# A change to a kernel

A Trainium2 kernel in Tile for eight cores. Each change is traced through the code before it is run; then its result is given, and at the end why.

## The inputs

From the reference program:

~~~python
D_MODEL = 1024
BATCH = 1
SEQ = 512
DEPTH = 2
CHUNK = 64
EXPAND = 2
D_INNER = EXPAND * D_MODEL
POOL_WINDOWS = (2, 4, 8, 16)
N_POOL_GROUPS = len(POOL_WINDOWS)
POOL_GROUP = D_INNER // N_POOL_GROUPS
HGRN_HEAD_DIM = 128
HGRN_HEADS = D_INNER // HGRN_HEAD_DIM
N_MIXERS = 2
N_POOL_LAYERS = (DEPTH + 1) // 2
N_HGRN_LAYERS = DEPTH // 2
EPS = 1e-6
kernel_name = "hybrid_pool_hgrn2_stream_encoder"
_drawn_inputs = setup_float32
def setup_float32(seed: int = 0) -> dict:
    key = jax.random.key(0)
    ks = jax.random.split(key, 12)
    f32 = jnp.float32
    x = jax.random.normal(ks[0], (BATCH, SEQ, D_MODEL), f32)
    norm_g = 1.0 + 0.05 * jax.random.normal(ks[1], (DEPTH, D_MODEL), f32)
    pool_w_in = jax.random.normal(ks[2], (N_POOL_LAYERS, D_MODEL, 2 * D_INNER), f32) * D_MODEL ** -0.5
    pool_w_grp = jax.random.normal(ks[3], (N_POOL_LAYERS, N_POOL_GROUPS, POOL_GROUP, POOL_GROUP), f32) * POOL_GROUP ** -0.5
    pool_scale = 1.0 + 0.1 * jax.random.normal(ks[4], (N_POOL_LAYERS, D_INNER), f32)
    pool_w_out = jax.random.normal(ks[5], (N_POOL_LAYERS, D_INNER, D_MODEL), f32) * D_INNER ** -0.5
    hgrn_w_in = jax.random.normal(ks[6], (N_HGRN_LAYERS, D_MODEL, 4 * D_INNER), f32) * D_MODEL ** -0.5
    hgrn_lower_bounds = 0.5 * jax.random.normal(ks[7], (DEPTH, D_INNER), f32)
    hgrn_norm_g = 1.0 + 0.05 * jax.random.normal(ks[8], (N_HGRN_LAYERS, D_INNER), f32)
    hgrn_w_out = jax.random.normal(ks[9], (N_HGRN_LAYERS, D_INNER, D_MODEL), f32) * D_INNER ** -0.5
    final_g = 1.0 + 0.05 * jax.random.normal(ks[10], (D_MODEL,), f32)
    return {"x": x, "norm_g": norm_g, "pool_w_in": pool_w_in, "pool_w_grp": pool_w_grp,
            "pool_scale": pool_scale, "pool_w_out": pool_w_out, "hgrn_w_in": hgrn_w_in,
            "hgrn_lower_bounds": hgrn_lower_bounds, "hgrn_norm_g": hgrn_norm_g,
            "hgrn_w_out": hgrn_w_out, "final_g": final_g}
def setup_float32(seed=0):
    import zlib
    import numpy as np
    out = dict(_drawn_inputs(seed))
    spreads = {}
    factors = {}
    for name, (base, spread) in spreads.items():
        noise = np.random.default_rng([zlib.crc32(name.encode()), seed]).standard_normal(out[name].shape)
        drawn = base * np.exp(spread * noise) if base else spread * noise
        out[name] = __import__('jax').numpy.asarray(drawn.astype(out[name].dtype))
    for name, factor in factors.items():
        out[name] = (out[name] * factor).astype(out[name].dtype)
    return out
def setup_inputs():
    return {k: jnp.asarray(v).astype(jnp.bfloat16) for k, v in setup_float32(0).items()}
~~~

## The kernel

This version passes the check below.

~~~python
import numpy as np
import ml_dtypes
import concourse.bass as bass
from concourse import mybir
A = mybir.ActivationFunctionType
O = mybir.AluOpType
F = mybir.dt.float32
B = mybir.dt.bfloat16
U8 = mybir.dt.uint8
EPS = 1e-6
GROUPS = [list(range(8))]
LB_FLOOR = 2.0 ** -15
def input_shard_spec():
    quad = ("core_a", "core_b")
    octo = ("core_a", "core_b", "hbm")
    return {
        "pool_w_grp": (None, quad, None, None),
        "pool_w_out": (None, quad, None),
        "pool_scale": (None, quad),
        "hgrn_lower_bounds": (None, octo),
        "hgrn_norm_g": (None, octo),
    }
def _pool_tables():
    tab = np.zeros((8, 128, 544), np.float32)
    for core in range(8):
        g, th = core // 2, core % 2
        w = 2 << g
        for t in range(2):
            for i in range(128):
                pos = t * 256 + th * 128 + i
                cnt = float(min(pos + 1, w))
                tab[core, i, t * 256 + i] = 1.0
                tab[core, i, t * 256 + 128 + i] -= 1.0
                for back in range(min(pos + 1, w)):
                    s = i - back
                    if s >= 0:
                        tab[core, s, t * 256 + 128 + i] += 1.0 / cnt
                    else:
                        tab[core, t * 32 + 32 + s, 512 + t * 16 + i] += 1.0 / cnt
    return (tab * 32.0).astype(ml_dtypes.bfloat16)
def _statics():
    st = np.zeros((128, 480), np.float32)
    pi = np.arange(128)
    st[:, 0:128] = np.eye(128)
    st[:, 128:256] = pi[:, None] % 32 == pi[None, :] % 32
    st[:, 256:384] = (pi[:, None] // 16 == pi[None, :] // 16) & (pi[:, None] <= pi[None, :])
    for r in range(8):
        for j in range(16):
            st[r * 16 + j, 384 + (r % 2) * 16 + j] = 1.0
    for t in range(2):
        for th in range(2):
            for j in range(16):
                st[(2 * t + th) * 16 + j, 416 + t * 32 + th * 16 + j] = 1.0
    return st.astype(ml_dtypes.bfloat16)
def kernel(tc, ins, outs):
    nc = tc.nc
    tab_d = nc.inline_tensor(_pool_tables(), name="pool_tab")
    st_d = nc.inline_tensor(_statics(), name="static_tab")
    with tc.sbuf_pool(name="w", bufs=1) as wp, tc.sbuf_pool(name="s", bufs=1) as sb, \
            tc.psum_pool(name="ps", bufs=8) as pp:
        with tc.manual_schedule():
            _body(tc, nc, ins, outs[0], tab_d, st_d, wp, sb, pp)
def _body(tc, nc, ins, out, tab_d, st_d, wp, sb, pp):
    sp, act, dve, pool, pe = nc.sync, nc.scalar, nc.vector, nc.gpsimd, nc.tensor
    def ps(dt=F):
        return pp.tile([128, 512 if dt == F else 1024], dt, name="ps", tag="ps")
    xt = [wp.tile([128, 1024], B, name=f"xt{t}") for t in range(2)]
    xh = wp.tile([128, 1024], B, name="xh")
    tab = wp.tile([128, 544], B, name="tab")
    rows = wp.tile([8, 128], B, name="rows")
    rows2 = wp.tile([10, 128], B, name="rows2")
    w_v = wp.tile([128, 8, 512], B, name="w_v", tag="w_v")
    w_g = wp.tile([128, 8, 512], B, name="w_g", tag="w_g")
    w_m = wp.tile([128, 4, 512], B, name="w_m", tag="w_m")
    w_o = wp.tile([128, 4, 1024], B, name="w_o")
    st = wp.tile([128, 480], B, name="st")
    xo = wp.tile([64, 1024], B, name="xo")
    g1q = wp.tile([128, 256], B, name="g1q")
    gfq = wp.tile([128, 256], B, name="gfq")
    w_h = wp.tile([128, 8, 1024], B, name="w_h")
    w_2 = wp.tile([128, 16, 1024], B, name="w_2")
    zeros = sb.tile([128, 512], B, name="zeros")
    xsum = sb.tile([128, 128], F, name="xsum")
    mask = sb.tile([128, 128], U8, name="mask")
    identf = sb.tile([128, 128], F, name="identf")
    dve.memset(zeros[:], 0.0)
    pool.memset(xh[64:128, :], 0.0)
    wm = ins["pool_w_grp"][0, 0].rearrange("(k p) c -> p k c", p=128)
    act.dma_start(out=xh[0:32, :], in_=ins["x"][0, 96:128, :])
    act.dma_start(out=w_m[:, 0:2, :], in_=wm[:, 0:2, :])
    pid = sp.partition_id()
    g_off = (pid // 2) * 512
    th_off = (pid % 2) * 128
    sp.dma_start(out=xt[0][:], in_=ins["x"][0, bass.ds(th_off, 128), :])
    sp.dma_start(out=tab[:], in_=tab_d[bass.ds(pid, 1), :, :].rearrange("o p f -> (o p) f"))
    sp.dma_start(out=xh[32:64, :], in_=ins["x"][0, bass.ds(th_off + 224, 32), :])
    sp.dma_start(out=xt[1][:], in_=ins["x"][0, bass.ds(th_off + 256, 128), :])
    act.dma_start(out=rows[:], in_=ins["norm_g"][0, :].rearrange("(k p) -> k p", p=128))
    wi = ins["pool_w_in"][0].rearrange("(k p) c -> p k c", p=128)
    for n in range(2):
        sp.dma_start(out=w_v[:, :, n * 256:n * 256 + 256], in_=wi[:, :, bass.ds(g_off + n * 256, 256)])
    for n in range(2):
        sp.dma_start(out=w_g[:, :, n * 256:n * 256 + 256], in_=wi[:, :, bass.ds(g_off + 2048 + n * 256, 256)])
    sp.dma_start(out=rows2[0:4, :], in_=ins["pool_scale"][0].rearrange("(k p) -> k p", p=128))
    sp.dma_start(out=rows2[4:8, :], in_=ins["hgrn_lower_bounds"].rearrange("l (h p) -> (l h) p", p=128))
    sp.dma_start(out=rows2[8:10, :], in_=ins["hgrn_norm_g"][0].rearrange("(h p) -> h p", p=128))
    sp.dma_start(out=w_m[:, 2:4, :], in_=wm[:, 2:4, :])
    wo = ins["pool_w_out"][0].rearrange("(k p) c -> p k c", p=128)
    for n in range(2):
        sp.dma_start(out=w_o[:, :, n * 512:n * 512 + 512], in_=wo[:, :, n * 512:n * 512 + 512])
    sp.dma_start(out=st[:], in_=st_d[:])
    sp.dma_start(out=xo[:], in_=ins["x"][0].rearrange("(T f) c -> T f c", T=4)[:, bass.ds(pid * 16, 16), :])
    for dst, src in ((g1q, ins["norm_g"][1]), (gfq, ins["final_g"])):
        sp.dma_start(out=dst[:], in_=src.rearrange("(q c) -> q c", q=4).unsqueeze(1).to_broadcast([4, 32, 256]))
    wh = ins["hgrn_w_in"][0].rearrange("(k p) c -> p k c", p=128)
    def load_wh(part):
        sp.dma_start(out=w_h[:, :, part * 256:part * 256 + 256],
                     in_=wh[:, :, bass.ds(pid * 256 + part * 2048, 256)])
    load_wh(1)
    load_wh(0)
    act.preload_act_table_set("silu_and_others")
    nhalf = sb.tile([128, 8], F, name="nhalf")
    pool.memset(nhalf[:], -0.5)
    def warm(n):
        if n:
            p = ps()
            for _ in range(n):
                pe.matmul(p[:], zeros[:, 0:128], zeros[:], start=True, stop=True)
    mk = lambda nm, shape, dt: [sb.tile(shape, dt, name=f"{nm}_{u}") for u in range(2)]
    bcum = mk("bcum", [128, 2, 257], F)
    yp = mk("yp", [128, 1024], B)
    yr = mk("yr", [128, 1024], B)
    hT = mk("hT", [128, 2, 16, 8], B)
    HT = mk("HT", [128, 2, 8, 16, 8], B)
    zs = mk("zs", [128, 8, 64], B)
    zr = mk("zr", [128, 8, 64], B)
    osb = mk("osb", [128, 256], B)
    oall = mk("oall", [32, 8, 1024], B)
    shared = [x[:] for x in (*yr, *HT, *zr, *oall)]
    with tc.collective(replica_groups=GROUPS, shared_outs=shared, sems=8) as cc:
        sems = list(cc.sems)
        def exchange(dst, dst_ap, src_ap, **pat):
            s = sems.pop(0)
            inc = cc.remote_dma_broadcast_einops(dst_ap, src_ap, remote_sem=s, **pat)
            cc.wait_inc(s, inc, acquire=[dst[:]])
        ss = sb.tile([128, 3], F, name="ss")
        sp2 = sb.tile([128, 4], F, name="sp2")
        sph = sb.tile([64, 2], F, name="sph")
        junk = sb.tile([128, 1024], B, name="junk")
        junk2 = sb.tile([128, 1024], B, name="junk2")
        r0 = sb.tile([128, 3], F, name="r0")
        cst = sb.tile([128, 18], F, name="cst")
        rr = sb.tile([128, 544], B, name="rr")
        XT = [sb.tile([128, 8, 2, 128], B, name=f"XT_{u}", tag=f"big{u}") for u in range(2)]
        c0, c1 = slice(0, 512), slice(512, 1024)
        def sq_dve(dst, x, n):
            dve.scalar_tensor_tensor(junk2[0:n, 0:x.shape[-1]], x, 1.0, x, O.mult, O.mult, accum_out=dst)
        def sq_act(dst, x, n):
            act.activation(junk[0:n, 0:x.shape[-1]], x, A.Square, accum_out=dst)
        def r_pow(i, lo, hi):
            pool.tensor_tensor(r0[lo:hi, i:i + 1], ss[lo:hi, i:i + 1], nhalf[lo:hi, 0:1], O.pow)
        sq_dve(sph[0:32, 0:1], xh[0:32, c0], 32)
        sq_act(sph[0:32, 1:2], xh[0:32, c1], 32)
        dve.scalar_tensor_tensor(ss[0:32, 0:1], sph[0:32, 0:1], 1024 * EPS, sph[0:32, 1:2], O.add, O.add)
        r_pow(0, 0, 32)
        sq_dve(sp2[:, 0:1], xt[0][:, c0], 128)
        sq_act(sp2[:, 1:2], xt[0][:, c1], 128)
        dve.scalar_tensor_tensor(ss[:, 1:2], sp2[:, 0:1], 1024 * EPS, sp2[:, 1:2], O.add, O.add)
        r_pow(1, 0, 128)
        warm(11)
        pc = ps()
        pe.matmul(pc[:, 0:8], rows[:], tab[0:8, 0:8], start=True, stop=True)
        warm(2)
        dve.memset(rr[:, 512:544], 0.0)
        dve.tensor_scalar(rr[0:32, 512:528], tab[0:32, 512:528], r0[0:32, 0:1], None, O.mult)
        dve.tensor_scalar(cst[:, 0:8], pc[:, 0:8], 1.0 / 32, None, O.mult)
        dve.tensor_scalar(rr[:, 0:256], tab[:, 0:256], r0[:, 1:2], None, O.mult)
        act.activation(junk[32:64, :], xh[32:64, :], A.Square, accum_out=sph[32:64, 0:1])
        sq_dve(sp2[:, 2:3], xt[1][:, c0], 128)
        sq_act(sp2[:, 3:4], xt[1][:, c1], 128)
        def ss1x():
            dve.tensor_scalar(ss[32:64, 0:1], sph[32:64, 0:1], 1024 * EPS, None, O.add)
            dve.scalar_tensor_tensor(ss[:, 2:3], sp2[:, 2:3], 1024 * EPS, sp2[:, 3:4], O.add, O.add)
            r_pow(0, 32, 64)
            r_pow(2, 0, 128)
        def rr1():
            dve.tensor_scalar(rr[:, 256:512], tab[:, 256:512], r0[:, 2:3], None, O.mult)
            dve.tensor_scalar(rr[32:64, 528:544], tab[32:64, 528:544], r0[32:64, 0:1], None, O.mult)
        for u in range(2):
            pool.memset(bcum[u][:, :, 0:1], 0.0)
        ones = sb.tile([128, 128], B, name="ones")
        pool.memset(ones[:], 1.0)
        epsc = sb.tile([128, 1], F, name="epsc")
        pool.memset(epsc[:], EPS)
        def transp(t):
            for k in range(8):
                p = ps()
                pe.matmul(p[:, 0:256], xt[t][:, k * 128:k * 128 + 128],
                          rr[:, t * 256:t * 256 + 256], start=True, stop=True)
                pe.matmul(p[:, 128:144], xh[:, k * 128:k * 128 + 128],
                          rr[:, 512 + t * 16:528 + t * 16], start=False, stop=True, skip_group_check=True)
                if t == 0 and k == 4:
                    ss1x()
                dst = XT[t][:, k].rearrange("p b c -> p (b c)")
                if k % 2 == 0:
                    dve.tensor_scalar(dst, p[:, 0:256], cst[:, k:k + 1], None, O.mult)
                else:
                    act.activation(dst, p[:, 0:256], A.Copy, scale=cst[:, k:k + 1])
        pT = mk("pT", [128, 4, 128], B)
        sg = mk("sg", [128, 4, 128], B)
        z0 = mk("z0", [128, 4, 128], B)
        pv, pg = {}, {}
        def proj0(bank, w, t, x, mts):
            if t not in bank:
                bank[t] = ps()
            for mt in mts:
                for k in range(8):
                    pe.matmul(bank[t][:, mt * 128:mt * 128 + 128], w[:, k, mt * 128:mt * 128 + 128], XT[t][:, k, x, :],
                              start=(k == 0), stop=(k == 7))
        def v0_evac(t):
            dve.tensor_copy(pT[t][:].rearrange("p a b -> p (a b)"), pv[t][:])
        def g0_evac(t):
            act.activation(sg[t][:].rearrange("p a b -> p (a b)"), pg[t][:], A.Silu)
        def grp(t, mts=(0, 1, 2, 3), pm=None):
            pm = pm or ps()
            for mt in mts:
                for k in range(4):
                    pe.matmul(pm[:, mt * 128:mt * 128 + 128], w_m[:, k, mt * 128:mt * 128 + 128],
                              pT[t][:, k, :], start=(k == 0), stop=(k == 3))
            return pm
        def z0_mul(t, pm, mts=(0, 1, 2, 3)):
            for mt in mts:
                dve.scalar_tensor_tensor(z0[t][:, mt, :], pm[:, mt * 128:mt * 128 + 128], cst[:, 8 + mt:9 + mt],
                                         sg[t][:, mt, :], O.mult, O.mult)
        py0 = {}
        def y0(t, n):
            p = py0[t, n] = ps()
            for k in range(4):
                pe.matmul(p[:], z0[t][:, k, :], w_o[:, k, n * 512:n * 512 + 512],
                          start=(k == 0), stop=(k == 3))
        def y0_evac(t, n, eng):
            dst = yp[t][:, n * 512:n * 512 + 512]
            if eng is dve:
                dve.tensor_copy(dst, py0[t, n][:])
            else:
                act.activation(dst, py0[t, n][:], A.Copy)
        def y0_send(t):
            exchange(yr[t], yr[t][:], yp[t][:], rearrange="R (S p) f -> S (R p) f")
        h1 = sb.tile([128, 2, 256], F, name="h1")
        hn = sb.tile([128, 2, 256], B, name="hn")
        ss1 = sb.tile([128, 2], F, name="ss1")
        ms1 = sb.tile([128, 2], F, name="ms1")
        r1 = sb.tile([128, 2], F, name="r1")
        jk = sb.tile([128, 256], B, name="jk")
        ph, pn, pt = {}, {}, {}
        ident = st[:, 0:128]
        def n_x(t):
            ph[t] = ps()
            for q in range(4):
                pe.matmul(ph[t][q * 32:q * 32 + 32, 0:256], st[0:64, 416 + t * 32:448 + t * 32],
                          xo[:, q * 256:q * 256 + 256], start=True, stop=False, tile_position=(0, q * 32))
        def n_sum(t):
            for q in range(4):
                pe.matmul(ph[t][q * 32:q * 32 + 32, 0:256], st[:, 384:416], yr[t][:, q * 256:q * 256 + 256],
                          start=False, stop=True, tile_position=(0, q * 32))
            act.activation(jk[:], ph[t][:, 0:256], A.Square, accum_out=ss1[:, t:t + 1])
        def n_h1(t):
            dve.tensor_copy(h1[:, t, :], ph[t][:, 0:256])
        def n_r(t):
            pn[t] = ps()
            pe.matmul(pn[t][:, 0:1], xsum[:], ss1[:, t:t + 1], start=True, stop=True)
            dve.tensor_scalar(ms1[:, t:t + 1], pn[t][:, 0:1], 1.0 / 1024, EPS, O.mult, O.add)
            pool.tensor_tensor(r1[:, t:t + 1], ms1[:, t:t + 1], nhalf[:, 0:1], O.pow)
        def rsq(dst, src):
            act.activation(dst, src, A.Ln, scale=1.0 / 1024, bias=epsc[:])
            act.activation(dst, dst, A.Exp, scale=-0.5)
        def n_rx(t):
            pn[t] = ps()
            pe.matmul(pn[t][:, 0:1], xsum[:], ss1[:, t:t + 1], start=True, stop=True)
            rsq(r1[:, t:t + 1], pn[t][:, 0:1])
        def n_hn(t):
            dve.scalar_tensor_tensor(hn[:, t, :], ph[t][:, 0:256], r1[:, t:t + 1], g1q[:], O.mult, O.mult)
        def n_tr(t):
            for c in range(2):
                p = pt[t, c] = ps(B)
                pe.transpose(p[:, 0:128], hn[:, t, c * 128:c * 128 + 128], ident)
        def n_send(t):
            dst = hT[t][:].rearrange("p a j (q c) -> p c q (a j)", c=2)
            for c in range(2):
                srcp = pt[t, c][:, 0:128].rearrange("p (q f) -> p q f", q=4)
                if c == 0 or t == 1:
                    dve.tensor_copy(dst[:, c], srcp)
                else:
                    act.activation(dst[:, c], srcp, A.Copy)
            exchange(HT[t], HT[t][:].rearrange("p a r j k -> p a r (j k)"),
                     hT[t][:].rearrange("p a j k -> p a (j k)"), repeat="R p a f -> S p a R f")
        ldiff = sb.tile([128, 2], F, name="ldiff")
        ltan = sb.tile([128, 2], F, name="ltan")
        lbv = sb.tile([128, 2], F, name="lbv")
        om = sb.tile([128, 2], F, name="om")
        lnom = sb.tile([128, 2], F, name="lnom")
        nlnom = sb.tile([128, 2], F, name="nlnom")
        ngf = sb.tile([128, 2], F, name="ngf")
        transp(0)
        rr1()
        proj0(pv, w_v, 0, 1, (0, 1))
        transp(1)
        pc2 = ps()
        pe.matmul(pc2[:, 0:10], rows2[:], tab[0:10, 0:10], start=True, stop=True)
        dve.tensor_scalar(cst[:, 8:18], pc2[:, 0:10], 1.0 / 32, None, O.mult)
        proj0(pv, w_v, 0, 1, (2, 3))
        pool.tensor_tensor(ldiff[:], cst[:, 14:16], cst[:, 12:14], O.subtract)
        act.activation(ltan[:], ldiff[:], A.Tanh, scale=0.5)
        pool.tensor_scalar(lbv[:], ltan[:], 0.5, 0.5, O.mult, O.add)
        pool.tensor_scalar(lbv[:], lbv[:], LB_FLOOR, None, O.max)
        pool.tensor_scalar(om[:], ltan[:], -0.5, 0.5, O.mult, O.add)
        pool.tensor_scalar(om[:], om[:], LB_FLOOR, None, O.max)
        v0_evac(0)
        proj0(pv, w_v, 1, 1, (0, 1))
        proj0(pg, w_g, 0, 0, (0, 1, 2, 3))
        g0_evac(0)
        pm0 = grp(0)
        z0_mul(0, pm0)
        proj0(pv, w_v, 1, 1, (2, 3))
        v0_evac(1)
        n_x(0)
        n_x(1)
        y0(0, 0)
        y0_evac(0, 0, dve)
        y0(0, 1)
        y0_evac(0, 1, act)
        y0_send(0)
        dve.tensor_copy(xsum[:], st[:, 128:256])
        pool.tensor_copy(mask[:], st[:, 256:384])
        dve.tensor_copy(w_h[:, 0, 512:513], yp[0][:, 1023:1024])
        load_wh(2)
        proj0(pg, w_g, 1, 0, (0, 1, 2, 3))
        g0_evac(1)
        n_sum(0)
        dve.tensor_copy(w_h[:, 0, 768:769], yr[0][:, 1023:1024])
        load_wh(3)
        pm1 = grp(1, (0, 1))
        n_r(0)
        grp(1, (2, 3), pm1)
        z0_mul(1, pm1, (0,))
        n_hn(0)
        z0_mul(1, pm1, (1, 2, 3))
        y0(1, 0)
        n_tr(0)
        n_send(0)
        y0_evac(1, 0, dve)
        y0(1, 1)
        y0_evac(1, 1, act)
        y0_send(1)
        n_h1(0)
        act.preload_act_table_set("natural_log_exp_and_others")
        act.activation(lnom[:], om[:], A.Ln)
        dve.tensor_scalar(nlnom[:], lnom[:], -1.0, None, O.mult)
        dve.tensor_copy(identf[:], st[:, 0:128])
        warm(4)
        w2 = ins["hgrn_w_out"][0].rearrange("(k p) c -> p k c", p=128)
        def load_w2(gate, ks):
            dve.tensor_copy(w_2[:, ks[0]:ks[-1] + 2:2, 0:1].rearrange("p a b -> p (a b)"), gate)
            for k in ks:
                sp.dma_start(out=w_2[:, k:k + 2, :], in_=w2[:, k:k + 2, :])
        Hm = [HT[t][:].rearrange("p a r j k -> p k a (r j)") for t in range(2)]
        ra = wp.tile([128, 8, 512], B, name="ra", tag="w_v")
        rb = wp.tile([128, 8, 512], B, name="rb", tag="w_g")
        rc = wp.tile([128, 4, 512], B, name="rc", tag="w_m")
        q1, k1, qi, ki = ([ra[:, 2 * i], ra[:, 2 * i + 1]] for i in range(4))
        eq, AL, sgm, gcl = ([rb[:, 2 * i], rb[:, 2 * i + 1]] for i in range(4))
        vv, ALl = ([rc[:, 2 * i], rc[:, 2 * i + 1]] for i in range(2))
        fcl = mk("fcl", [128, 512], F)
        eL = [sb.tile([128, 2, 512], F, name=f"eL_{u}", tag=f"big{u}") for u in range(2)]
        ee = [x[:, 0] for x in eL]
        Ls = [x[:, 1] for x in eL]
        Ms = mk("Ms", [128, 512], F)
        fd = mk("fd", [128, 164], F)
        fc = mk("fc", [128, 164], F)
        QL = {hs: mk(f"QL{hs}", [128, 256 // hs, hs], B) for hs in (64, 32, 16)}
        KL = {hs: mk(f"KL{hs}", [128, 256 // hs, hs], B) for hs in (64, 32, 16)}
        kT = mk("kT", [128, 512], B)
        U0 = sb.tile([128, 2, 128], B, name="U0")
        S2 = sb.tile([128, 2, 128], B, name="S2")
        S3 = sb.tile([128, 2, 128], B, name="S3")
        sqo = mk("sqo", [128, 512], B)
        pq, pv1, pg1, po_, pss, pal, pu_, pk_ = ({} for _ in range(8))
        hc = lambda h: slice(h * 256, h * 256 + 256)
        ac = lambda a: slice(a * 128, a * 128 + 128)
        def proj_f(t, h):
            p = ps()
            for k in range(8):
                pe.matmul(p[:, 0:256], w_h[:, k, 256 + h * 128:384 + h * 128], Hm[t][:, k],
                          start=(k == 0), stop=(k == 7))
            return p
        def clamp(t, h, p):
            dve.tensor_scalar(fcl[t][:, hc(h)], p[:, 0:256], -60.0, lnom[:, h:h + 1], O.max, O.subtract)
        def elm(t, h):
            act.activation(ee[t][:, hc(h)], fcl[t][:, hc(h)], A.Exp, scale=-1.0, bias=nlnom[:, h:h + 1])
            act.activation(Ls[t][:, hc(h)], ee[t][:, hc(h)], A.Ln, bias=1.0)
            act.activation(Ms[t][:, hc(h)], ee[t][:, hc(h)], A.Ln, scale=lbv[:, h:h + 1], bias=1.0)
        def wsum(t, h):
            pool.tensor_tensor(fcl[t][:, hc(h)], fcl[t][:, hc(h)], Ls[t][:, hc(h)], O.add)
        def proj_q(t, h):
            if h == 0:
                pq[t] = ps()
            for k in range(8):
                pe.matmul(pq[t][:, hc(h)], w_h[:, k, h * 128:128 + h * 128], Hm[t][:, k],
                          start=(k == 0), stop=(k == 7))
        def proj_g(t, h):
            if h == 0:
                pg1[t] = ps()
            for k in range(8):
                pe.matmul(pg1[t][:, hc(h)], w_h[:, k, 768 + h * 128:896 + h * 128], Hm[t][:, k],
                          start=(k == 0), stop=(k == 7))
        def proj_v(t, th):
            if th == 0:
                pv1[t] = ps()
            for k in range(8):
                pe.matmul(pv1[t][:, hc(th)], Hm[t][:, k, th], w_h[:, k, 512:768], start=(k == 0), stop=(k == 7))
        def v_evac(t):
            act.activation(vv[t], pv1[t][:], A.Copy)
        def g_clamp(t):
            dve.tensor_scalar(fcl[t][:], pg1[t][:], -60.0, None, O.max)
        def g_exp(t):
            act.activation(ee[t], fcl[t][:], A.Exp, scale=-1.0)
            act.activation(ee[t], ee[t], A.Ln, bias=1.0)
            act.activation(ee[t], ee[t], A.Exp, scale=-1.0)
        def g_div(t):
            dve.tensor_tensor(ee[t], fcl[t][:], ee[t], O.mult)
        bc = [x[:, :, 1:257] for x in bcum]
        def cum(t, h):
            dve.tensor_tensor_scan(bc[t][:, h], Ms[t][:, hc(h)], Ls[t][:, hc(h)], 0.0, O.add, O.subtract)
        def refsub(t, h):
            v = bc[t][:, h].rearrange("p (n e) -> p n e", e=16)
            dve.tensor_tensor(Ms[t][:, hc(h)].rearrange("p (n e) -> p n e", e=16), v,
                              v[:, :, 7].unsqueeze(2).to_broadcast([128, 16, 16]), O.subtract)
        def wadd(t, h):
            dve.tensor_tensor(fcl[t][:, hc(h)], fcl[t][:, hc(h)], Ms[t][:, hc(h)], O.add)
        def factors(t, eng, kinds):
            R = bc[t].rearrange("p h (n e) -> p h n e", e=16)[:, :, :, 7]
            bst = bcum[t][:, :, 0:256].rearrange("p h (t e) -> p h t e", e=128)[:, :, :, 0]
            ben = bc[t].rearrange("p h (t e) -> p h t e", e=128)[:, :, :, 127]
            for kind in kinds:
                if kind == 5:
                    eng.tensor_tensor(fd[t][:, 160:164].rearrange("p (h t) -> p h t", h=2), ben, bst, O.subtract)
                    continue
                if kind < 2:
                    ref, g = (bst, ben)[kind], 2
                else:
                    hs = 256 >> kind
                    ref, g = bc[t].rearrange("p h (i e) -> p h i e", e=2 * hs)[:, :, :, hs - 1], 128 // hs
                eng.tensor_tensor(fd[t][:, kind * 32:kind * 32 + 32].rearrange("p (h i n) -> p h i n", h=2, i=g),
                                  R.rearrange("p h (i n) -> p h i n", i=g),
                                  ref.unsqueeze(3).to_broadcast([128, 2, g, 16 // g]), O.subtract)
        def exps(t, h):
            act.activation(eq[t][:, hc(h)], Ms[t][:, hc(h)], A.Exp)
            act.activation(k1[t][:, hc(h)], fcl[t][:, hc(h)], A.Exp, scale=-1.0)
        def fexps(t):
            act.activation(fd[t][:], fd[t][:], A.Abs)
            act.activation(fc[t][:], fd[t][:], A.Exp, scale=-1.0)
        def dec(t, a):
            return fc[t][:, 160 + a:161 + a]
        def bcf(t, kind, i, lo, hi):
            f = fc[t][:, kind * 32:kind * 32 + 32].rearrange("p (i n) -> p i n", i=i)[:, :, lo:hi]
            return f.unsqueeze(3).to_broadcast([128, i, hi - lo, 16])
        def tok(x, i, lo, hi):
            return x.rearrange("p (i n e) -> p i n e", i=i, e=16)[:, :, lo:hi, :]
        def mul_q1(t):
            dve.tensor_tensor(q1[t], pq[t][:], eq[t], O.mult)
        def mul_ki(t, eng):
            eng.tensor_tensor(tok(ki[t], 1, 0, 32), tok(k1[t], 1, 0, 32), bcf(t, 1, 1, 0, 32), O.mult)
        def mul_qi(t, eng):
            eng.tensor_tensor(tok(qi[t], 1, 0, 32), tok(q1[t], 1, 0, 32), bcf(t, 0, 1, 0, 32), O.mult)
        def mul_ql(t, hss):
            for hs in hss:
                n, i = hs // 16, 256 // hs
                pool.tensor_tensor(QL[hs][t][:].rearrange("p i (n e) -> p i n e", e=16), tok(q1[t], i, n, 2 * n),
                                   bcf(t, {64: 2, 32: 3, 16: 4}[hs], i, n, 2 * n), O.mult)
        def mul_kl(t, hss):
            for hs in hss:
                n, i = hs // 16, 256 // hs
                dve.tensor_tensor(KL[hs][t][:].rearrange("p i (n e) -> p i n e", e=16), tok(k1[t], i, 0, n),
                                  bcf(t, {64: 2, 32: 3, 16: 4}[hs], i, 0, n), O.mult)
        def kt(t):
            pk = ps(B)
            aa = (0, 1, 2, 3) if t == 0 else (0, 2)
            for i, a in enumerate(aa):
                pe.transpose(pk[:, ac(i)], ki[t][:, ac(a)], ident)
            pk_[t] = pk
        def kt_evac(t):
            n = (512, 256)[t]
            act.activation(kT[t][:, 0:n], pk_[t][:, 0:n], A.Copy)
        def leaf(t):
            pl = ps()
            for a in range(4):
                pe.matmul(pl[:, ac(a)], k1[t][:, ac(a)], q1[t][:, ac(a)], start=True, stop=True)
            return pl
        def leaf_evac(t, pl):
            dve.copy_predicated(ALl[t].rearrange("p (a b) -> p a b", a=4),
                                mask[:].unsqueeze(1).to_broadcast([128, 4, 128]),
                                pl[:].rearrange("p (a b) -> p a b", a=4))
        def offd(t):
            po = ps()
            pe.matmul(po[:], zeros[:, 0:128], zeros[:], start=True, stop=True)
            for hs in (64, 32, 16):
                for i in range(256 // hs):
                    s0 = (i * 2 * hs) % 128
                    c0 = i * 2 * hs + hs
                    pe.matmul(po[s0:s0 + hs, c0:c0 + hs], KL[hs][t][:, i, :], QL[hs][t][:, i, :],
                              start=False, stop=True, skip_group_check=True)
            pal[t] = po
        def al_evac(t):
            act.activation(AL[t], pal[t][:], A.Copy)
        def vt(t, h, th):
            return vv[t][:, th * 256 + h * 128:th * 256 + h * 128 + 128]
        def state0():
            pu = ps()
            for a in range(4):
                pe.matmul(pu[:, ac(a)], kT[0][:, ac(a)], vt(0, a // 2, a % 2), start=True, stop=True)
            dve.tensor_copy(U0[:], pu[:].rearrange("p (h t c) -> p h t c", h=2, t=2)[:, :, 0])
            for h in range(2):
                dve.scalar_tensor_tensor(S2[:, h, :], U0[:, h, :], dec(0, 2 * h + 1), pu[:, ac(2 * h + 1)],
                                         O.mult, O.add)
        def state1():
            pu = ps()
            for h in range(2):
                pe.matmul(pu[:, ac(h)], kT[1][:, ac(h)], vt(1, h, 0), start=True, stop=True)
            for h in range(2):
                dve.scalar_tensor_tensor(S3[:, h, :], S2[:, h, :], dec(1, 2 * h), pu[:, ac(h)], O.mult, O.add)
        def o_mm(t):
            p = po_[t] = ps()
            for a in (0, 2, 1, 3):
                h, th = a // 2, a % 2
                T = 2 * t + th
                pe.matmul(p[:, ac(a)], vt(t, h, th), ALl[t][:, ac(a)], start=True, stop=False)
                if T > 0:
                    state = (None, U0, S2, S3)[T][:, h, :]
                    pe.matmul(p[:, ac(a)], state, qi[t][:, ac(a)], start=False, stop=False)
                pe.matmul(p[:, ac(a)], vt(t, h, th), AL[t][:, ac(a)], start=False, stop=True)
        def o_sq(t):
            act.activation(sqo[t][:], po_[t][:], A.Square)
        def o_g(t):
            for h in range(2):
                dve.scalar_tensor_tensor(Ls[t][:, hc(h)], po_[t][:, hc(h)], cst[:, 16 + h:17 + h], ee[t][:, hc(h)],
                                         O.mult, O.mult)
        def o_ss(t):
            pss[t] = ps()
            pe.matmul(pss[t][:], ones[:], sqo[t][:], start=True, stop=True)
        def o_r(t):
            act.activation(Ms[t][:], pss[t][:], A.Ln, scale=1.0 / 128, bias=epsc[:])
            act.activation(Ms[t][:], Ms[t][:], A.Exp, scale=-0.5)
        def o_send(t):
            for h in range(2):
                v = lambda x: x[:, hc(h)].rearrange("p (a s j) -> p a s j", a=2, s=8)
                dst = zs[t][:].rearrange("p s (h a j) -> p h a s j", h=2, a=2)[:, h]
                dve.tensor_tensor(dst, v(Ls[t]), v(Ms[t][:]), O.mult)
            exchange(zr[t], zr[t][:], zs[t][:], rearrange="R p S f -> S p R f")
        ss3 = sb.tile([128, 2], F, name="ss3")
        r3 = sb.tile([128, 2], F, name="r3")
        py = {}
        def yproj(t, rs):
            for r in rs:
                for h in range(2):
                    for q in range(4):
                        pe.matmul(py[t][q * 32:q * 32 + 32, 0:256], zr[t][:, r, h * 32:h * 32 + 32],
                                  w_2[:, r * 2 + h, q * 256:q * 256 + 256],
                                  start=False, stop=True, tile_position=(0, q * 32), skip_group_check=True)
        def yres(t):
            py[t] = ps()
            pe.matmul(py[t][:, 0:256], identf[:], h1[:, t, :], start=True, stop=True)
        def final_a(t):
            act.activation(jk[:], py[t][:, 0:256], A.Square, accum_out=ss3[:, t:t + 1])
        def final_b(t):
            p2 = ps()
            pe.matmul(p2[:, 0:1], xsum[:], ss3[:, t:t + 1], start=True, stop=True)
            rsq(r3[:, t:t + 1], p2[:, 0:1])
            dve.scalar_tensor_tensor(osb[t][:], py[t][:, 0:256], r3[:, t:t + 1], gfq[:], O.mult, O.mult)
            exchange(oall[t], oall[t][:].rearrange("p r (q f) -> p r q f", q=4),
                     osb[t][:].rearrange_multi_partition("(q p) f -> q p f", q=4), repeat="R q p f -> S p R q f")
        def store(t):
            for th in range(2):
                r0w = t * 256 + th * 128
                eng = sp if th == 0 else act
                eng.dma_start(out=out[0, r0w:r0w + 128, :].rearrange("(r j) c -> j r c", r=8),
                              in_=oall[t][th * 16:th * 16 + 16, :, :])
        pool.memset(ALl[0], 0.0)
        pool.memset(ALl[1], 0.0)
        p0 = [None, None]
        p1 = [None, None]
        p0[0] = proj_f(0, 0)
        n_sum(1)
        clamp(0, 0, p0[0])
        load_w2(yr[1][:, 0:2], (0, 2))
        p0[1] = proj_f(0, 1)
        n_rx(1)
        elm(0, 0)
        n_hn(1)
        clamp(0, 1, p0[1])
        proj_q(0, 0)
        n_tr(1)
        n_send(1)
        wsum(0, 0)
        cum(0, 0)
        elm(0, 1)
        refsub(0, 0)
        wadd(0, 0)
        n_h1(1)
        proj_q(0, 1)
        exps(0, 0)
        wsum(0, 1)
        cum(0, 1)
        factors(0, dve, (1, 2))
        factors(0, pool, (3, 4, 0, 5))
        refsub(0, 1)
        wadd(0, 1)
        proj_v(0, 0)
        proj_v(0, 1)
        exps(0, 1)
        fexps(0)
        mul_q1(0)
        proj_g(0, 0)
        p1[0] = proj_f(1, 0)
        mul_ki(0, dve)
        mul_ql(0, (64, 32, 16))
        v_evac(0)
        mul_kl(0, (64,))
        load_w2(HT[1][:, 0, 0, 0, 0:6], (4, 6, 8, 10, 12, 14))
        clamp(1, 0, p1[0])
        p1[1] = proj_f(1, 1)
        elm(1, 0)
        mul_kl(0, (32,))
        clamp(1, 1, p1[1])
        proj_g(0, 1)
        mul_kl(0, (16,))
        wsum(1, 0)
        kt(0)
        pl0 = leaf(0)
        offd(0)
        elm(1, 1)
        cum(1, 0)
        refsub(1, 0)
        wadd(1, 0)
        proj_q(1, 0)
        proj_q(1, 1)
        exps(1, 0)
        kt_evac(0)
        wsum(1, 1)
        cum(1, 1)
        factors(1, dve, (1, 2))
        factors(1, pool, (3, 4, 0, 5))
        refsub(1, 1)
        wadd(1, 1)
        leaf_evac(0, pl0)
        exps(1, 1)
        fexps(1)
        g_clamp(0)
        state0()
        al_evac(0)
        mul_qi(0, pool)
        proj_v(1, 0)
        g_exp(0)
        mul_q1(1)
        mul_ki(1, dve)
        mul_ql(1, (64, 32, 16))
        o_mm(0)
        proj_v(1, 1)
        g_div(0)
        mul_kl(1, (64, 32, 16))
        o_sq(0)
        v_evac(1)
        proj_g(1, 0)
        o_ss(0)
        o_g(0)
        kt(1)
        pl1 = leaf(1)
        proj_g(1, 1)
        o_r(0)
        kt_evac(1)
        g_clamp(1)
        leaf_evac(1, pl1)
        mul_qi(1, pool)
        offd(1)
        g_exp(1)
        al_evac(1)
        state1()
        o_send(0)
        o_mm(1)
        g_div(1)
        o_sq(1)
        o_g(1)
        yres(0)
        o_ss(1)
        o_r(1)
        yres(1)
        o_send(1)
        yproj(0, range(8))
        final_a(0)
        final_b(0)
        yproj(1, range(8))
        final_a(1)
        final_b(1)
        store(0)
        store(1)
~~~

## The check

Each version is built for the chip and then run in the instruction-level simulator with its race detector on. The run must end, and the outputs must be finite and agree with the reference within bounds. A version can fail by a data race, a semaphore race, a deadlock, NaN or inf, wrong values, a read of memory that it has not written, or a refusal by the build. The simulator fills memory that was never written with NaN and refuses most reads of bytes that still belong to an earlier tile. Tile gives a tile its slot at its first write; tiles of one tag take their slots in the order in which the code first writes them, while other ready work may be reordered; a deadlock over slots is found when the kernel is built. The race detector takes semaphore waits and drains, with what follows from them, as order. Queue order serves between TensorE's matmuls and transposes, except in the row-tile case below; on another engine it does not order a compute instruction's write after an earlier compute instruction's read, whatever the distance. It also counts as data races, when nothing orders them, two engines on one PSUM bank and 32-partition quadrant, reads included; two matmuls from different row tiles of one tiling mode into one bank and quadrant; and two Pool instructions in which different Q7 cores both read or both write the same 16 partitions, the cores being counted from each operand's start partition. A wait on an engine's compute instruction covers its earlier compute instructions. Most reads of SBUF or PSUM bytes last written under another tensor's name are refused, padding included.

## Change 1, to the kernel above

~~~diff
--- before.py
+++ after.py
@@ -178,11 +178,10 @@
         act.activation(junk[32:64, :], xh[32:64, :], A.Square, accum_out=sph[32:64, 0:1])
         sq_dve(sp2[:, 2:3], xt[1][:, c0], 128)
         sq_act(sp2[:, 3:4], xt[1][:, c1], 128)
-        def ss1x():
-            dve.tensor_scalar(ss[32:64, 0:1], sph[32:64, 0:1], 1024 * EPS, None, O.add)
-            dve.scalar_tensor_tensor(ss[:, 2:3], sp2[:, 2:3], 1024 * EPS, sp2[:, 3:4], O.add, O.add)
-            r_pow(0, 32, 64)
-            r_pow(2, 0, 128)
+        dve.scalar_tensor_tensor(ss[:, 2:3], sp2[:, 2:3], 1024 * EPS, sp2[:, 3:4], O.add, O.add)
+        r_pow(2, 0, 128)
+        dve.tensor_scalar(ss[32:64, 0:1], sph[32:64, 0:1], 1024 * EPS, None, O.add)
+        r_pow(0, 32, 64)
         def rr1():
             dve.tensor_scalar(rr[:, 256:512], tab[:, 256:512], r0[:, 2:3], None, O.mult)
             dve.tensor_scalar(rr[32:64, 528:544], tab[32:64, 528:544], r0[32:64, 0:1], None, O.mult)
@@ -199,8 +198,6 @@
                           rr[:, t * 256:t * 256 + 256], start=True, stop=True)
                 pe.matmul(p[:, 128:144], xh[:, k * 128:k * 128 + 128],
                           rr[:, 512 + t * 16:528 + t * 16], start=False, stop=True, skip_group_check=True)
-                if t == 0 and k == 4:
-                    ss1x()
                 dst = XT[t][:, k].rearrange("p b c -> p (b c)")
                 if k % 2 == 0:
                     dve.tensor_scalar(dst, p[:, 0:256], cst[:, k:k + 1], None, O.mult)
@@ -288,7 +285,7 @@
             dst = hT[t][:].rearrange("p a j (q c) -> p c q (a j)", c=2)
             for c in range(2):
                 srcp = pt[t, c][:, 0:128].rearrange("p (q f) -> p q f", q=4)
-                if c == 0 or t == 1:
+                if t == 1:
                     dve.tensor_copy(dst[:, c], srcp)
                 else:
                     act.activation(dst[:, c], srcp, A.Copy)
@@ -305,18 +302,18 @@
         rr1()
         proj0(pv, w_v, 0, 1, (0, 1))
         transp(1)
+        proj0(pv, w_v, 0, 1, (2, 3))
+        v0_evac(0)
+        proj0(pv, w_v, 1, 1, (0, 1))
         pc2 = ps()
         pe.matmul(pc2[:, 0:10], rows2[:], tab[0:10, 0:10], start=True, stop=True)
         dve.tensor_scalar(cst[:, 8:18], pc2[:, 0:10], 1.0 / 32, None, O.mult)
-        proj0(pv, w_v, 0, 1, (2, 3))
         pool.tensor_tensor(ldiff[:], cst[:, 14:16], cst[:, 12:14], O.subtract)
         act.activation(ltan[:], ldiff[:], A.Tanh, scale=0.5)
         pool.tensor_scalar(lbv[:], ltan[:], 0.5, 0.5, O.mult, O.add)
         pool.tensor_scalar(lbv[:], lbv[:], LB_FLOOR, None, O.max)
         pool.tensor_scalar(om[:], ltan[:], -0.5, 0.5, O.mult, O.add)
         pool.tensor_scalar(om[:], om[:], LB_FLOOR, None, O.max)
-        v0_evac(0)
-        proj0(pv, w_v, 1, 1, (0, 1))
         proj0(pg, w_g, 0, 0, (0, 1, 2, 3))
         g0_evac(0)
         pm0 = grp(0)
@@ -337,6 +334,8 @@
         proj0(pg, w_g, 1, 0, (0, 1, 2, 3))
         g0_evac(1)
         n_sum(0)
+        act.preload_act_table_set("natural_log_exp_and_others")
+        act.activation(lnom[:], om[:], A.Ln)
         dve.tensor_copy(w_h[:, 0, 768:769], yr[0][:, 1023:1024])
         load_wh(3)
         pm1 = grp(1, (0, 1))
@@ -345,16 +344,14 @@
         z0_mul(1, pm1, (0,))
         n_hn(0)
         z0_mul(1, pm1, (1, 2, 3))
-        y0(1, 0)
         n_tr(0)
         n_send(0)
+        y0(1, 0)
         y0_evac(1, 0, dve)
         y0(1, 1)
         y0_evac(1, 1, act)
         y0_send(1)
         n_h1(0)
-        act.preload_act_table_set("natural_log_exp_and_others")
-        act.activation(lnom[:], om[:], A.Ln)
         dve.tensor_scalar(nlnom[:], lnom[:], -1.0, None, O.mult)
         dve.tensor_copy(identf[:], st[:, 0:128])
         warm(4)
@@ -384,6 +381,7 @@
         S2 = sb.tile([128, 2, 128], B, name="S2")
         S3 = sb.tile([128, 2, 128], B, name="S3")
         sqo = mk("sqo", [128, 512], B)
+        zo, rz = eq, AL
         pq, pv1, pg1, po_, pss, pal, pu_, pk_ = ({} for _ in range(8))
         hc = lambda h: slice(h * 256, h * 256 + 256)
         ac = lambda a: slice(a * 128, a * 128 + 128)
@@ -421,13 +419,18 @@
         def v_evac(t):
             act.activation(vv[t], pv1[t][:], A.Copy)
         def g_clamp(t):
-            dve.tensor_scalar(fcl[t][:], pg1[t][:], -60.0, None, O.max)
+            dve.tensor_scalar(gcl[t], pg1[t][:], -60.0, None, O.max)
         def g_exp(t):
-            act.activation(ee[t], fcl[t][:], A.Exp, scale=-1.0)
-            act.activation(ee[t], ee[t], A.Ln, bias=1.0)
-            act.activation(ee[t], ee[t], A.Exp, scale=-1.0)
+            act.activation(ee[t], gcl[t], A.Exp, scale=-1.0)
+            if t == 0:
+                pool.tensor_scalar(ee[t], ee[t], 1.0, None, O.add)
+                pool.tensor_tensor(sgm[t], gcl[t], ee[t], O.divide)
+            else:
+                act.activation(ee[t], ee[t], A.Ln, bias=1.0)
+                act.activation(ee[t], ee[t], A.Exp, scale=-1.0)
         def g_div(t):
-            dve.tensor_tensor(ee[t], fcl[t][:], ee[t], O.mult)
+            if t == 1:
+                dve.tensor_tensor(sgm[t], gcl[t], ee[t], O.mult)
         bc = [x[:, :, 1:257] for x in bcum]
         def cum(t, h):
             dve.tensor_tensor_scan(bc[t][:, h], Ms[t][:, hc(h)], Ls[t][:, hc(h)], 0.0, O.add, O.subtract)
@@ -542,19 +545,19 @@
             act.activation(sqo[t][:], po_[t][:], A.Square)
         def o_g(t):
             for h in range(2):
-                dve.scalar_tensor_tensor(Ls[t][:, hc(h)], po_[t][:, hc(h)], cst[:, 16 + h:17 + h], ee[t][:, hc(h)],
+                dve.scalar_tensor_tensor(zo[t][:, hc(h)], po_[t][:, hc(h)], cst[:, 16 + h:17 + h], sgm[t][:, hc(h)],
                                          O.mult, O.mult)
         def o_ss(t):
             pss[t] = ps()
             pe.matmul(pss[t][:], ones[:], sqo[t][:], start=True, stop=True)
         def o_r(t):
             act.activation(Ms[t][:], pss[t][:], A.Ln, scale=1.0 / 128, bias=epsc[:])
-            act.activation(Ms[t][:], Ms[t][:], A.Exp, scale=-0.5)
+            act.activation(rz[t], Ms[t][:], A.Exp, scale=-0.5)
         def o_send(t):
             for h in range(2):
                 v = lambda x: x[:, hc(h)].rearrange("p (a s j) -> p a s j", a=2, s=8)
                 dst = zs[t][:].rearrange("p s (h a j) -> p h a s j", h=2, a=2)[:, h]
-                dve.tensor_tensor(dst, v(Ls[t]), v(Ms[t][:]), O.mult)
+                dve.tensor_tensor(dst, v(zo[t]), v(rz[t]), O.mult)
             exchange(zr[t], zr[t][:], zs[t][:], rearrange="R p S f -> S p R f")
         ss3 = sb.tile([128, 2], F, name="ss3")
         r3 = sb.tile([128, 2], F, name="r3")
@@ -651,48 +654,47 @@
         factors(1, pool, (3, 4, 0, 5))
         refsub(1, 1)
         wadd(1, 1)
-        leaf_evac(0, pl0)
+        fexps(1)
         exps(1, 1)
-        fexps(1)
-        g_clamp(0)
+        mul_q1(1)
+        mul_ki(1, dve)
+        mul_qi(0, pool)
+        mul_ql(1, (64, 32, 16))
+        mul_kl(1, (64, 32, 16))
         state0()
         al_evac(0)
-        mul_qi(0, pool)
+        leaf_evac(0, pl0)
         proj_v(1, 0)
+        proj_v(1, 1)
+        g_clamp(0)
         g_exp(0)
-        mul_q1(1)
-        mul_ki(1, dve)
-        mul_ql(1, (64, 32, 16))
-        o_mm(0)
-        proj_v(1, 1)
-        g_div(0)
-        mul_kl(1, (64, 32, 16))
-        o_sq(0)
         v_evac(1)
         proj_g(1, 0)
-        o_ss(0)
-        o_g(0)
         kt(1)
+        kt_evac(1)
+        offd(1)
+        al_evac(1)
         pl1 = leaf(1)
-        proj_g(1, 1)
-        o_r(0)
-        kt_evac(1)
-        g_clamp(1)
         leaf_evac(1, pl1)
         mul_qi(1, pool)
-        offd(1)
+        o_mm(0)
+        o_sq(0)
+        proj_g(1, 1)
+        o_g(0)
+        o_ss(0)
+        state1()
+        g_clamp(1)
+        o_r(0)
+        yres(0)
+        yres(1)
         g_exp(1)
-        al_evac(1)
-        state1()
+        o_mm(1)
         o_send(0)
-        o_mm(1)
+        o_sq(1)
         g_div(1)
-        o_sq(1)
         o_g(1)
-        yres(0)
         o_ss(1)
         o_r(1)
-        yres(1)
         o_send(1)
         yproj(0, range(8))
         final_a(0)
~~~

### Trace

1. The diff, in order.
 - `ss1x` is dissolved: the `ss`/`r0` work for t=1 runs before `transp(0)`, column 2 first.
 - `n_send`: for t=0 both copies go to ScalarE; buffers `pt`, `hT[0]`.
 - `pc2` and the lower-bound chain move behind `v0_evac(0)` and half of `pv[1]`.
 - The activation table preload and `lnom` move up behind `n_sum(0)`.
 - `y0(1, 0)` moves behind `n_send(0)`.
 - `zo, rz = eq, AL` are new names for slices of `rb`.
 - `g_clamp`, `g_exp` and `g_div` use `gcl` and `sgm`; t=0 divides on Pool.
 - `o_g`, `o_r` and `o_send` use `zo` and `rz`.
 - The tail is reordered and `yres` moves earlier.

2. Statistics. `r_pow(2, 0, 128)` reads `ss[:, 2:3]`, written on the line above from `sp2[:, 2:3]` and `sp2[:, 3:4]`, both written just before. `r_pow(0, 32, 64)` reads `ss[32:64, 0:1]`, made from `sph[32:64, 0:1]`, which the ScalarE Square wrote. `nhalf` is set far above. `rr1()` reads `r0[:, 2:3]` and `r0[32:64, 0:1]`, both now written earlier. Could the Pool core rule catch the pair? Counted from start partition 32, the second power runs on cores 0 and 1, while the full-height one reads `nhalf` rows 32 to 63 with cores 2 and 3. The old order issued the same two powers next to each other with the same operands, only swapped. The overlapping read is symmetric, and so is the overlapping write of `r0` rows 32 to 63. The swap adds no new overlapping pair of operands.

3. `n_send(0)`. `pt[0, 0]` and `pt[0, 1]` are separate PSUM tiles, so separate banks. ScalarE reads bf16 PSUM and writes bf16 SBUF; the Trainium skill's PSUM page allows a read of any dtype there. All of `hT[0]` is written before the exchange: c=0 and c=1 cover it.

4. The moved `pc2`. `cst[:, 8:18]` is first read by `ldiff`, after the new position; `z0_mul(0)` is later still. `om` is ready before `lnom`, which now follows `n_sum(0)`. Does a later ScalarE function need the old set? The last Silu is `g0_evac(1)`, before the preload; Tanh is earlier. What follows up to the tail is Copy, then Square, Exp, Ln and Abs, the functions that the tail already used under this set.

5. Exchange order. The eight `sems.pop(0)` calls still run in the order y0_send(0), n_send(0), y0_send(1), n_send(1), o_send(0), o_send(1), final_b(0), final_b(1). Every core runs the same order, so no send waits on a later one.

6. PSUM slots, eight in tag `ps`. Through the front, `ph[0]` and `ph[1]` stay open. At `pm1` there are also `pn[0]`, then two `pt`, then one or two `y0` tiles: at most about seven even if nothing were released early, and `n_send(0)` now releases both `pt` before `y0(1, 0)`.
 Tail at the first changed line: `pg1[0]`, `pl0`, `pal[0]`, `pq[1]` are open, four. `mul_q1(1)` closes `pq[1]`; state0's `pu` makes four; `al_evac(0)` and `leaf_evac(0)` leave `pg1[0]`. `pv1[1]` makes two; `g_clamp(0)` and `v_evac(1)` leave none. Then `pg1[1]`, with `pk`, `pal[1]` and `pl1` each closed in turn. `po_[0]`, `pss[0]` and state1's `pu` reach four. `py[0]` and `py[1]` follow, then `po_[1]` and `pss[1]`: four. Every last reader precedes the need for a ninth slot, so no slot cycle forms.

7. Aliases in `rb`. Slices 0,1 are `eq`; 2,3 `AL`; 4,5 `sgm`; 6,7 `gcl`. Does `zo[0]` overwrite a live `eq[0]`? Its only reader, `mul_q1(0)`, is far above `o_g(0)`. For t=1, `mul_q1(1)` precedes `o_g(1)`. Does `rz[0]` overwrite a live `AL[0]`? `o_mm(0)` reads it; `o_r(0)` comes after `o_ss(0)`. For t=1: `al_evac(1)` writes, `o_mm(1)` reads, `o_r(1)` writes, `o_send(1)` reads. Tile tracks these write-after-read pairs, and TensorE's reading matmuls precede the write in code order. All of it is one tensor name, `rb`.

8. Gate. t=0: `g_clamp(0)` writes `gcl[0]` from `pg1[0]`, complete since `proj_g(0, 1)`. ScalarE writes `ee[0]`, Pool adds 1 in place, then divides into `sgm[0]`. All operands are SBUF, so Pool is legal, and all start at partition 0, so each core keeps its own rows. The clamp bounds exp at e^60, about 1.1e26, finite in float32; the quotient is finite. The printed code does not use `O.divide` elsewhere; the GPSIMD page of the Trainium skill does not list it, while Pool tensor_tensor already takes `O.pow` here. That is a residual doubt with no line against it.
 t=1: `g_clamp(1)` follows `proj_g(1, 1)`; `g_exp(1)` and then `g_div(1)` write `sgm[1]` before `o_g(1)`. The dropped `g_div(0)` call has no work left, since `g_exp(0)` already wrote `sgm[0]`.

9. Recurrence order. `fexps(1)` reads `fd[1]` after both `factors(1, …)` calls. `mul_q1(1)` follows both `exps(1, h)`. `mul_qi(0, pool)` precedes `o_mm(0)`. `state0()` gives `U0` and `S2`; `o_mm(0)` needs `U0`. `kt(1)` reads `ki[1]` and `kt_evac(1)` comes before `state1()`, which precedes `o_mm(1)` and supplies `S3`. `v_evac(1)` precedes `state1()`. `offd(1)` follows `mul_kl(1)` and `mul_ql(1)`; `leaf_evac(1)` and `mul_qi(1)` precede `o_mm(1)`.

10. Early `yres`. `h1[:, 0]` and `h1[:, 1]` were written long before. The start matmul sets the 256 columns of all quadrants in its own bank; the later `yproj` matmuls add to them. Other start matmuls in between use other live slots, so they clear no bits there. Do two engines meet in a bank? `o_sq` and `o_g` both read `po_[t]` as before, and Tile serialises same-bank accesses by different engines.

11. Precision. `gcl`, `sgm`, `zo` and `rz` are now bf16 where float32 stood. Each adds a relative error of about 2^-9 on a product that is rounded to bf16 in `zs` anyway; the sums of the square statistics stay in float32. This is small beside the existing bf16 operands.

12. Weighing. The riskiest new accesses are `rz` over `AL` and the Pool divide. The first closes on `o_mm(t)` standing before `o_r(t)`; the second rests on Pool's elementwise path with SBUF operands. Slots, exchange order and first writes all hold, so a pass is forecast, with the divide and the rounding as remaining doubts.

Verdict before the run: it passes the check (chance of passing: 87 in 100).

### Result

The version was refused by the build.

~~~text
AssertionError: tensor_tensor on nc.gpsimd: divide with in0 dt.bfloat16, in1 dt.float32 and out dt.bfloat16 has no Pool-engine datapath: with a floating-point out the Pool engine runs only pow, or add, subtract and mult on floating-point inputs (neuron-cc: NCC_IBIR766 "the Pool engine only supports pow/add/subtract/mult for float TensorTensor", or NCC_IXCG966 / NCC_IXCG083 when in0 is a 32- or 64-bit integer); use nc.vector.tensor_tensor
~~~

## Trying a fix

The build refuses a Pool `tensor_tensor` with op divide, in0 bfloat16, in1 float32 and out bfloat16. The change's new line in `g_exp`, `pool.tensor_tensor(sgm[t], gcl[t], ee[t], O.divide)`, matches: `gcl` and `sgm` are slices of the bfloat16 tile `rb`, and `ee` is a slice of the float32 tile `eL`. It is reached for t=0. The message allows Pool only pow, add, subtract and mult with a floating-point out, so no operand dtype cures it. Step 8 left this as a doubt only. The repair can supply the same quotient on an engine that has the operation; the message names `nc.vector.tensor_tensor`. This keeps the Pool add and leaves ScalarE with one Exp for t=0. No other printed line divides; the other Pool `tensor_tensor` calls use pow, add, subtract or mult.

~~~diff
--- before.py
+++ after.py
@@ -425,5 +425,5 @@
             if t == 0:
                 pool.tensor_scalar(ee[t], ee[t], 1.0, None, O.add)
-                pool.tensor_tensor(sgm[t], gcl[t], ee[t], O.divide)
+                dve.tensor_tensor(sgm[t], gcl[t], ee[t], O.divide)
             else:
                 act.activation(ee[t], ee[t], A.Ln, bias=1.0)
~~~

VectorE takes the divide that Pool lacks. It waits for the Pool add, whose inputs and predecessors all stand earlier in the code, so no wait cycle forms. The denominator lies between 1 and about 1.1e26, so the quotient is finite, and `o_g(0)` reads `sgm[0]` later on the same engine. No tile or PSUM slot is added. The remaining risks are a refusal of divide on VectorE as well, or a race or rounding fault in the reordered tail that the build error hid. Chance of passing: 82 in 100.

The patched version stopped with an error in the simulator.

~~~text
concourse.bass_interp.WorkerFailure: Worker process crashed during simulation: 1 (exit code 1), 2 (exit code 1), 4 (exit code 1), 5 (exit code 1), 6 (exit code 1), 7 (exit code 1), 8 (exit code 1)
Worker 1 raised NotImplementedError: DVE TensorTensor wait:S[Pool_88]>=39 out=[dt.bfloat16@rb_573_set+2048:[[4096, 128], [1, 512]]] in=[dt.bfloat16@rb_573_set+3072:[[4096, 128], [1, 512]], dt.float32@eL_0_577_set:[[1024, 128], [1, 512]]] op=AluOpType.divide  update:S[DVE_88]++1 layer=timed_kernel: divide has no VectorE implementation on trn2 (neuron-cc rejects it); use GpSimd
(The other workers' errors are in this exception's `raised`, and on stderr.)
~~~

### A second try, on top of the first

The first try's reading of the refusal was right, but its patch fell short: the build's divide error is gone, yet VectorE has no divide either. The printed worker error names the patched line. Its out, `rb` at byte 2048 of the row, lies past `eq` and `AL` and is `sgm[0]`; in0 at 3072 is `gcl[0]`; the float32 input in `eL_0` is `ee[0]`. Its wait on Pool matches the add of 1. The other workers' errors are not printed. The repair must form `gcl / (1 + e)` without divide. Pool runs pow and mult: raising `1 + e` to -0.5 through `nhalf`, as `r_pow` does, then squaring, gives the reciprocal, and one mult gives the gate. This keeps the t=0 quotient on Pool, as the change intended, and adds no Ln or Exp on ScalarE.

~~~diff
--- before.py
+++ after.py
@@ -425,5 +425,7 @@
             if t == 0:
                 pool.tensor_scalar(ee[t], ee[t], 1.0, None, O.add)
-                dve.tensor_tensor(sgm[t], gcl[t], ee[t], O.divide)
+                pool.tensor_tensor(ee[t], ee[t], nhalf[:, 0:1].to_broadcast([128, 512]), O.pow)
+                pool.tensor_tensor(ee[t], ee[t], ee[t], O.mult)
+                pool.tensor_tensor(sgm[t], gcl[t], ee[t], O.mult)
             else:
                 act.activation(ee[t], ee[t], A.Ln, bias=1.0)
~~~

Only pow and mult remain on Pool; pow takes float32 operands as in `r_pow`, and the last mult has the dtypes of `mul_qi(0, pool)`. All operands start at partition 0, so each Q7 core keeps its rows. At the clamp the power is about 1e-13 and its square about 1e-26, both normal in float32. No tile or slot is added. New is the broadcast exponent; a fault later in the reordered tail could still be hidden by the early stop. Chance of passing: 86 in 100.

The patched version passed the check.

The run confirms the gate built from pow and mult; nothing was run on a chip. The patch cures the fault for the check, keeps the t=0 gate off ScalarE's Ln, and gives up the single divide for three Pool calls. The last try's "at byte 2048" is false: the row step of 4096 counts bfloat16 elements, so 2048 and 3072 are element offsets. "Only pow and mult remain on Pool" is false too: the `O.add` above the patch stays, as do the adds in `wsum`.

## Why change 1 failed

The rule that decides the case comes from the build's message: with a floating-point output, a Pool `tensor_tensor` runs only pow, or add, subtract and mult on floating-point inputs. The operation is at fault; placement, ordering and slots play no part. The first try's run adds a second rule: a `tensor_tensor` divide has no VectorE implementation on trn2 either. The build's advice names the instruction, not a divide that works there.

Before the change no line divided. `g_exp` reached the reciprocal on ScalarE by Exp, Ln and Exp, and `g_div` multiplied on VectorE.

On a chip. The build refuses this version, so no program exists and nothing reaches a chip.

The trace in hindsight. Step 8 went wrong. It reached the line, noted that "The printed code does not use `O.divide` elsewhere", and closed with "a residual doubt with no line against it". It checked memory and partitions, then leaned on `O.pow` being accepted there. One accepted operation says nothing of another. The printed code showed that the pair of operation and engine was new: every other Pool `tensor_tensor` is pow, add, subtract or mult. The exact rule needs knowledge of the builder. Step 12 then ranked the `rz` alias beside the divide.

Step 11's conclusion stands: the patched version keeps `gcl`, `sgm`, `zo` and `rz` in bf16 and agrees with the reference within the bounds. Its figure of 2^-9 is only rough for `gcl`, whose rounding also enters an exponential. Step 8 is also loose for t=1: `g_exp(1)` writes `ee[1]`, and only `g_div(1)` writes `sgm[1]`.

Step 6 counts the front short: `ph[0]`, `ph[1]`, `pm1`, `pn[0]`, two `pt` and two `y0` tiles make eight, not about seven, if none is released, which the eight slots still hold. Its last tail count of four, `py[0]`, `py[1]`, `po_[1]` and `pss[1]`, is right.

To carry over. When a change moves arithmetic to another engine or brings in an operation that the engine did not run before, check each operation with its operand dtypes against what that instruction supports on that engine; that `O.pow` builds on Pool does not show that `O.divide` does, and a refusal on one engine does not show that the other has it.
